# A change to a kernel

A Trainium2 kernel in raw Bass. Each change is traced through the code before it is run; then its result is given, and at the end why.

## The inputs

From the reference program:

~~~python
D_MODEL = 1024
BATCH = 1
SEQ = 512
DEPTH = 1
GDN_HEADS = 8
GDN_DK = 128
GDN_DV = 128
SSD_HEADS = 16
SSD_HEADDIM = 64
SSD_GROUPS = 2
SSD_STATE = 128
CONV_K = 4
CHUNK = 64
D_FF = 2816
FFN_CONV_K = 3
EPS = 1e-6
GDN_QK = GDN_HEADS * GDN_DK
GDN_V = GDN_HEADS * GDN_DV
SSD_D = SSD_HEADS * SSD_HEADDIM
SSD_BC = SSD_GROUPS * SSD_STATE
SSD_HPG = SSD_HEADS // SSD_GROUPS
MIX_WIDTH = GDN_V + SSD_D
GDN_CONV_CH = 2 * GDN_QK + GDN_V
SSD_CONV_CH = SSD_D + 2 * SSD_BC
IN_SPLITS = (GDN_QK, GDN_QK, GDN_V, GDN_V, GDN_HEADS, GDN_HEADS,
             SSD_D, SSD_D, SSD_BC, SSD_BC, SSD_HEADS)
D_IN_PROJ = sum(IN_SPLITS)
GRID_W = 64
CTX_LEN = 256
N_FOURIER_GROUPS = 4
FOURIER_GROUP_DIM = 128
FOURIER_WIDTH = N_FOURIER_GROUPS * FOURIER_GROUP_DIM
NA_HEADS = 8
HEAD_DIM = 64
NA_WIDTH = NA_HEADS * HEAD_DIM
IN_WIDTH = FOURIER_WIDTH + 3 * NA_WIDTH
WIN_ROWS = 8
WIN_COLS = 16
N_BRANCHES = 2
D_FF_2 = 4 * D_MODEL
ROPE_THETA = 10000.0
NORM_EPS = 1e-6
N_MOD = 6
def setup_inputs(seed=0):
    out = dict(first_inputs(seed))
    for name, value in second_inputs(seed + 1).items():
        if name != "x":
            out[name + "_2"] = value
    return out
def setup_inputs(seed=0):
    import zlib
    import numpy as np
    out = dict(_drawn_inputs(seed))
    spreads = {}
    factors = {'ssd_conv_b': 2.96,
     'ffn_conv_b': 3.436,
     'ctx_2': 4.15,
     'norm1_g_2': 8.0,
     'norm2_g_2': 12.384,
     'q_norm_g_2': 8.0,
     'k_norm_g_2': 8.0,
     'rpb_2': 8.0}
    for name, (base, spread) in spreads.items():
        noise = np.random.default_rng([zlib.crc32(name.encode()), seed]).standard_normal(out[name].shape)
        drawn = base * np.exp(spread * noise) if base else spread * noise
        out[name] = __import__('jax').numpy.asarray(drawn.astype(out[name].dtype))
    for name, factor in factors.items():
        out[name] = (out[name] * factor).astype(out[name].dtype)
    return out
~~~

## The kernel

This version passes the check below. Parts that the changes do not touch are left out, as marked.

~~~python
from contextlib import ExitStack
import concourse.bass as bass
import numpy as np
from concourse import mybir
F32 = mybir.dt.float32
F32R = mybir.dt.float32r
U32 = mybir.dt.uint32
ACT = mybir.ActivationFunctionType
ALU = mybir.AluOpType
AX = mybir.AxisListType
ds = bass.ds
P = 128
T = 512
NT = T // P
D = 1024
KD = D // P
H = 8
HS = 16
PD = 64
CH = 36
Q0, K0, V0, X0, B0, C0 = 0, 8, 16, 24, 32, 34
FF = 22
MF = 32
NADA = 48
EPS = 1e-6
LEVELS = 7
NEG = -1e30
GRID = 64
AH_ = 8
DH = 64
CTX = 256
NKEY = T + CTX
CONV_N = 0
Z_N = CONV_N + CH
WO_N = Z_N + 16
UP_N = WO_N + 16
DN_N = UP_N + 2 * FF + NADA
PR_N = DN_N + FF
GT_N = PR_N + 16
FA_N = GT_N + 16
# ... lines 41 to 43 left out
END_N = M2_N + MF
# ... lines 45 to 70 left out
def transforms():
    i = np.arange(T)
    ang = 2 * np.pi * (np.outer(i, i) % T) / T
    scale = (T * P) ** -0.5
    return np.stack([np.cos(ang) * scale, -np.sin(ang) * scale]).astype(np.float32)
IDENT, UPPER, ONES, NEGM, LEVEL = 0, P, 2 * P, 3 * P, 4 * P
COLMASK = LEVEL + 2 * LEVELS * P
DFT = COLMASK + GRID
COS = DFT + 2 * P
SIN = COS + NT * 32
FLIP = SIN + NT * 32
NCST = FLIP + P
FT_ = 0
X1_ = 0
FF_ = 4096
MR_ = 15360
M_ = CH * T
XN_ = M_
STG_ = M_ + 4096
LVL_ = STG_ + 640
CT_ = LVL_ + 1792
HT_ = CT_ + 1024
WB_ = M_ + 4096
YT_ = WB_ + 1024
F_, QK_, V_ = 4096, 6144, 11264
R1_ = 14336
QT_, KT_, C2_ = 22528, 24576, 27648
MT_ = 6144
M1_ = 4096
ARENA = 28800
QE_, R_, TT_, NM_, PP_, NW_, VN_, SD_, SS_ = (M_ + 1024 * i for i in range(9))
AP_, APT_, AG_, AO_ = R1_, R1_ + 2 * NKEY, R1_ + 4 * NKEY, R1_ + 4 * NKEY + 2048
BANKS = [[(4, 0), (5, 0), (6, 0), (7, 0)],
         [(0, 1), (1, 2), (2, 3), (3, 4), (4, 5), (5, 6)],
         [(6, 7), (7, 8), (0, 9), (1, 10), (2, 11), (3, 12)]]
STAGED = [96, 77, 96, 88, 80]
CONSTS, PARAMS = 2, 22
JK_ = 4096
QS_ = 28224
def program(nc, a, cst, dft, gmod, gpad, out):
    ctx = ExitStack()
    with ctx:
        def sb(name, shape, dt=F32):
            return ctx.enter_context(nc.sbuf_tensor(name, shape, dt))
        S = {}
        def sem(name):
            if name not in S:
                S[name] = ctx.enter_context(nc.semaphore(name))
            return S[name]
        WH = sb("w_high", [P, 2, 1024], F32R)
        WL = sb("w_low", [P, 2, 1024], F32R)
        AH = sb("act_high", [P, 4, 512], F32R)
        AL = sb("act_low", [P, 4, 512], F32R)
        HH = sb("h_high", [P, KD, T], F32R)
        HL = sb("h_low", [P, KD, T], F32R)
        SH = sb("small_w_high", [P, KD, 32], F32R)
        SL = sb("small_w_low", [P, KD, 32], F32R)
        CD4 = sb("cond_parts", [P, KD, 4], F32R)
        RAW = sb("w_raw", [P, 4, 1024])
        C1 = sb("masks", [P, 512])
        LV = sb("level_masks", [P, 2 * LEVELS, P], mybir.dt.uint8)
        PAR = sb("params", [P, 5, P])
        CW = sb("conv_params", [P, 5 * CH])
        A = sb("arena", [P, ARENA])
        PS = ctx.enter_context(nc.psum_tensor("acc", [P, 8, 512], F32))
        PSF = PS[:, :, :].rearrange("p a b -> p (a b)")
        small_at = [0]
        SM = sb("small", [P, 1600])
        def small(*shape):
            n = int(np.prod(shape))
            v = SM[:, small_at[0]:small_at[0] + n]
            small_at[0] += n
            assert small_at[0] <= 1600
            if len(shape) == 2:
                return v.rearrange("p (a b) -> p a b", b=shape[1])
            if len(shape) == 3:
                return v.rearrange("p (a b c) -> p a b c", b=shape[1], c=shape[2])
            return v
        def arena(at, *shape):
            v = A[:, at:at + int(np.prod(shape))]
            if len(shape) == 2:
                return v.rearrange("p (a b) -> p a b", b=shape[1])
            if len(shape) == 3:
                return v.rearrange("p (a b c) -> p a b c", b=shape[1], c=shape[2])
            return v
        IDN, UPR, ONE, NGM = (C1[:, k * P:(k + 1) * P] for k in range(4))
        FLP = UPR
        FT = arena(FT_, CH, T)
        XN = arena(XN_, NT, D)
        STG = arena(STG_, 5, P)
        LVF = arena(LVL_, 2 * LEVELS * P)
        CT = arena(CT_, 2, T)
        HT = arena(HT_, 2, T)
        WB = arena(WB_, D)
        YT = arena(YT_, D)
        X1 = arena(X1_, NT, D)
        FFT = arena(FF_, FF, T)
        MR = A[0:4, MR_:MR_ + 6 * D]
# ... lines 169 to 203 left out
        smax = small(AH_ * NT)
# ... lines 205 to 208 left out
        GT_T = arena(YT_, T)
        ssum = small(AH_ * NT)
        srec = small(AH_ * NT)
# ... lines 212 to 222 left out
        def blocks(eng, n, body, whole=0):
            full = n // 4 - whole
            if full > 1:
                with eng.Fori(0, full) as g:
                    for j in range(4):
                        body(g, j)
            else:
                full = 0
            for g in range(full, (n + 3) // 4):
                for j in range(min(4, n - 4 * g)):
                    body(g, j)
        def up_groups(eng, body):
            with eng.Fori(0, FF // 4) as cg:
                for i in range(4):
                    for j in range(4):
                        body(4 * cg + i, i, j, cg)
            for i in range(FF % 4):
                for j in range(4):
                    body(FF // 4 * 4 + i, i, j, FF // 4)
        def parts(n):
            if n % 4 < 2:
                return [WH[:, n % 2, :], WL[:, n % 2, :]]
            r = slice(2 * (n % 2), 2 * (n % 2) + 2)
            return [v[:, r, :].rearrange("p a b -> p (a b)") for v in (AH, AL)]
        block = ctx.enter_context(nc.Block())
        def up_to(v, n):
            return v.unsqueeze(2).to_broadcast([P, n, P])
        def each(v, n):
            return v.unsqueeze(1).to_broadcast([P, n, v.shape[1]])
        @block.sync
        def _(sp):
            for t in range(NT):
                sp.dma_start(XN[:, t, :], x_rows[t]).then_inc(sem(f"x_in{t}"), 16)
            def load(g, off, src, shape):
                sp.wait_ge(sem("w_low"), 4 * g + off + 1)
                dst = RAW[:, off % 4, :]
                if shape is not None:
                    dst = dst.rearrange("p (k c) -> p k c", c=shape)
                sp.dma_start(dst, src).then_inc(sem(f"w_in{off % 4}"), 16)
            def columns(n0, first, view, w=P, step=1):
                def body(g, j):
                    load(g, n0 + j, view[:, :, ds(first + g * (4 * w) + j * w, w)], w)
                return body
            def rows(n0, view):
                v = view.rearrange("(k p) n -> k p n", p=P)
                def body(g, j):
                    load(g, n0 + j, v[4 * g + j], None)
                return body
            blocks(sp, X0, columns(CONV_N, 0, w_in_v))
            blocks(sp, CH - X0, columns(CONV_N + X0, 5136, w_in_v))
# ... lines 273 to 276 left out
            def up(q, i, j, cg):
                if j < 2:
                    load(q, UP_N + j, w_up_v[:, :, ds(q * P + j * (FF * P), P)], P)
                else:
                    k = 2 * i + j - 2
                    load(q, UP_N + j, ada_rows[k * P:(k + 1) * P, ds(cg * D, D)], None)
# ... lines 283 to 303 left out
        def _(pe):
            def products(out_, wh, wl, xh, xl, start, stop):
                pe.matmul(out_, wh, xh, start=start, stop=False)
                pe.matmul(out_, wh, xl, start=False, stop=False)
                return pe.matmul(out_, wl, xh, start=False, stop=stop)
            def split_ready(g, off):
                pe.wait_ge(sem("w_low"), 4 * g + off + 1 + 4)
            def column_block(g, off, bank, xh, xl, n=T, first=None):
                split_ready(g, off)
                s = off % 2
                for k in range(KD):
                    if first is not None:
                        pe.wait_ge(sem("n_low"), first + k + 1)
                    c = slice(k * P, (k + 1) * P)
                    m = products(PS[:, bank, 0:n], WH[:, s, c], WL[:, s, c], xh[:, k, :], xl[:, k, :],
                                 k == 0, k == KD - 1)
                m.then_inc(sem("w_used"), 1)
# ... lines 321 to 334 left out
                def body(g, j, first=False, last=False):
                    row_block(g, n0 + j, j, a0, first and j == 0, last)
# ... lines 337 to 351 left out
            def turn(job, x, nt, tiles):
                pe.wait_ge(sem("n_x"), tiles + nt)
                for k in range(KD):
                    if 8 * job + k > 3:
                        pe.wait_ge(sem("n_low"), 8 * job + k - 3)
                    for t in range(nt):
                        m = pe.transpose(PS[:, 4 + k % 4, t * P:(t + 1) * P],
                                         x[:, t, k * P:(k + 1) * P], IDN)
                    m.then_inc(sem("n_turned"), 1)
# ... lines 361 to 368 left out
            def conv(g, j):
                pe.wait_ge(sem("conv_step"), 3 * (4 * g + j) + 3)
                column_block(g, CONV_N + j, j, HH, HL,
                             first=0 if isinstance(g, int) and g == 0 else None)
# ... lines 373 to 398 left out
            def four(q):
                return range(4 * q, 4 * q + 4)
            for c in range(NT):
                tc = slice(c * P, (c + 1) * P)
                def tile(at, h):
                    return arena(at + h * P, P)
# ... lines 405 to 522 left out
            def gated(g, j):
                pe.wait_ge(sem("z_step"), 4 * g + j + 1)
                column_block(g, Z_N + j, j, HH, HL)
# ... lines 526 to 535 left out
            def modulation(q, j, k):
                split_ready(q, UP_N + j)
                wh, wl = parts(j)
                for v in range(2):
                    vc = slice(v * 512, (v + 1) * 512)
                    pe.matmul(PS[0:4, 4 + v, :], CD4[:, k, :], wh[:, vc], start=k == 0, stop=False)
                    m = pe.matmul(PS[0:4, 4 + v, :], CD4[:, k, :], wl[:, vc], start=False,
                                  stop=k == KD - 1)
                m.then_inc(sem("w_used"), 1)
            def ffn(q, i, j, cg):
                if j < 2:
                    pe.wait_ge(sem("ffn_step"), 5 * q + [2, 4][j])
                    column_block(q, UP_N + j, j, HH, HL)
                else:
                    if i == 0 and j == 2:
                        pe.wait_ge(sem("mod_rows"), cg + 1)
                    modulation(q, j, 2 * i + j - 2)
# ... lines 553 to 568 left out
            XH = AH[:, :, :].rearrange("p a b -> p (a b)").rearrange("p (k t) -> p k t", t=CTX)
            XL = AL[:, :, :].rearrange("p a b -> p (a b)").rearrange("p (k t) -> p k t", t=CTX)
# ... lines 571 to 590 left out
            CD = arena(C2_ + GRID, 2 * P)
            V12 = arena(R1_, NT, 4, 2 * P)
            CSN = arena(R1_ + 4096, 2, NT, T)
# ... lines 594 to 604 left out
            for gr in range(4):
                for kt in range(NT):
                    for v in range(2):
                        m = pe.matmul(PS[:, 4 + gr, :], V12[:, kt, gr, v * P:(v + 1) * P],
                                      CSN[:, v, kt, :], start=kt == 0 and v == 0,
                                      stop=kt == NT - 1 and v == 1)
                m.then_inc(sem("f_done"), 1)
            QKt = arena(QK_, 10, 4, P)
            for i in range(10):
                pe.wait_ge(sem("qk_ready"), i + 1)
                if i > 3:
                    pe.wait_ge(sem("qk_turned_out"), i - 3)
                for f in range(4):
                    m = pe.transpose(PS[:, i % 4, f * P:(f + 1) * P], QKt[:, i, f, :], IDN)
                m.then_inc(sem("qk_turned"), 1)
            QT = arena(QT_, 4, T)
            KT = arena(KT_, 4, NKEY)
            V = arena(V_, 6, T)
            pe.wait_ge(sem("qk_turned_out"), 10)
            pe.wait_ge(sem("f_out"), 4)
            def scores(i):
                h, t = divmod(i, NT)
                r = slice(DH * (h % 2), DH * (h % 2) + DH)
                if i > 1:
                    pe.wait_ge(sem("at_o_out"), i - 1)
                pe.wait_ge(sem("bias_ready"), h + 1)
                pe.matmul(PS[:, 2 * (i % 2), :], FLP,
                          arena(AG_ + (h % 2) * 1024 + (7 - 2 * t) * GRID, T), start=True, stop=False)
                pe.matmul(PS[:, 2 * (i % 2), :], QT[r, h // 2, t * P:(t + 1) * P], KT[r, h // 2, 0:T],
                          start=False, stop=True)
                pe.matmul(PS[:, 2 * (i % 2) + 1, 0:CTX], QT[r, h // 2, t * P:(t + 1) * P],
                          KT[r, h // 2, T:NKEY], start=True, stop=True).then_inc(sem("at_scores"), 1)
            scores(0)
            for i in range(AH_ * NT):
                if i + 1 < AH_ * NT:
                    scores(i + 1)
                pe.wait_ge(sem("at_exp"), i + 1)
                if i > 1:
                    pe.wait_ge(sem("at_p_out"), 2 * (i - 1))
                for kt in range(6):
                    m = pe.transpose(PS[:, 4 + 2 * (i % 2) + kt // 4, (kt % 4) * P:(kt % 4 + 1) * P],
                                     arena(AP_ + (i % 2) * NKEY + kt * P, P), IDN)
                m.then_inc(sem("at_p_turned"), 1)
                pe.wait_ge(sem("at_p_out"), 2 * (i + 1))
                h = i // NT
                for kt in range(6):
                    m = pe.matmul(PS[:, 2 * (i % 2) + 1, 384:384 + DH],
                                  arena(APT_ + (i % 2) * NKEY + kt * P, P),
                                  V[:, kt, h * DH:(h + 1) * DH], start=kt == 0, stop=kt == 5)
                m.then_inc(sem("at_o"), 1)
            pe.wait_ge(sem("at_o_out"), AH_ * NT)
            for f in range(4):
                for t in range(NT):
                    m = pe.transpose(PS[:, 4 + f, t * P:(t + 1) * P],
                                     arena(AO_ + t * 512 + f * P, P), IDN)
                m.then_inc(sem("at_turned"), 1)
            def gate(g, j):
                pe.wait_ge(sem("gate_out"), 4 * g + j + 1)
                column_block(g, GT_N + j, j, HH, HL)
            blocks(pe, 16, gate)
            pe.wait_ge(sem("at_turned_out"), 4)
            pe.wait_ge(sem("gate_out"), 20)
            for b in range(4):
                for v in range(2):
                    n = FA_N + 2 * b + v
                    split_ready(0, n)
                    if b == 0:
                        pe.wait_ge(sem("branch_low"), 4 * (v + 1))
                    for mm in range(2):
                        if v == 0 and b:
                            pe.wait_ge(sem("merge_out"), 2 * b + mm - 1)
                        for k in range(4):
                            wc = slice(k * 256 + mm * P, k * 256 + mm * P + P)
                            xh = HH[:, k, :] if v else AH[:, k, :]
                            xl = HL[:, k, :] if v else AL[:, k, :]
                            m = products(PS[:, 2 * mm + v, :], WH[:, n % 2, wc], WL[:, n % 2, wc],
                                         xh, xl, k == 0, k == 3)
# ... lines 682 to 685 left out
            def mlp(g, j):
                pe.wait_ge(sem("mlp_out"), 4 * g + j + 1)
                column_block(g, M1_N + j, j, HH, HL,
                             first=32 if isinstance(g, int) and g == 0 and j == 0 else None)
            for j in range(4):
                mlp(0, j)
# ... lines 692 to 697 left out
        def _(act):
# ... lines 699 to 701 left out
            def par(dst, src):
                act.dma_start(dst, src).then_inc(sem("params_in"), 16)
            def as_rows(name, taps=False):
                v = a[name][0]
                return v.rearrange("k (t p) -> (k t) p", p=P) if taps else v.rearrange("(t p) -> t p", p=P)
# ... lines 707 to 728 left out
            def split(g, off):
                act.wait_ge(sem(f"w_in{off % 4}"), 16 * g + 16 * (off // 4 + 1))
                act.wait_ge(sem("w_used"), 4 * g + off + 1)
                f(WH[:, off % 2, :], RAW[:, off % 4, :], ACT.Copy).then_inc(sem("w_high"), 1)
            def used(g, off):
                act.wait_ge(sem("w_used"), 4 * g + off + 1 + 2)
            def act_split(g, j, a0, n0, src):
                act.wait_ge(sem("w_used"), 4 * g + j + n0 - 4 + 1 + 2)
                f(AH[:, (a0 + j) % 4, :], src[:, 4 * g + j, :], ACT.Copy).then_inc(sem("a_high"), 1)
            def norm(job, x, nt, tiles, ready):
                for t in range(nt):
                    if len(ready) == 2:
                        act.wait_ge(sem(ready[0]), ready[1] + t)
                    else:
                        act.wait_ge(sem(f"{ready[0]}{t}"), 16)
                    junk = arena(JK_, NT, D) if job in (0, 3) else XN
                    f(junk[:, t, :], x[:, t, :], ACT.Square,
                      accum_out=sumsq[:, tiles + t:tiles + t + 1]).then_inc(sem("n_square"), 1)
            def norm_high(job, nt):
                hh = HH if job != 3 else AH[:, :, :].rearrange("p a b -> p (a b)")\
                    .rearrange("p (k t) -> p k t", t=CTX)
                for k in range(KD):
                    act.wait_ge(sem("n_value"), 8 * job + k + 1)
                    f(hh[:, k, :], HT[:, k % 2, 0:nt * P], ACT.Copy).then_inc(sem("n_high"), 1)
            def down(n0, a0, n, src, ready):
                for j in range(2):
                    act.wait_ge(sem(ready[0]), ready[1](j))
                    act_split(0, j, a0, n0, src)
                def body(g, j):
                    if not isinstance(g, int) or 4 * g + j + 2 < n:
                        act.wait_ge(sem(ready[0]), ready[1](4 * g + j + 2))
                        act_split(g + (j + 2) // 4, (j + 2) % 4, a0, n0, src)
                    if not isinstance(g, int) or n0 + 4 * g + j + 2 < END_N:
                        split(g, n0 + j + 2)
                blocks(act, n, body, whole=1)
# ... lines 764 to 768 left out
            act.wait_ge(sem("cond"), 2)
            f(CD4[:, :, 0:2], cond, ACT.Copy).then_inc(sem("small_high"), 1)
            f(SH[:, :, :], small_w, ACT.Copy).then_inc(sem("small_high"), 1)
            split(0, 0)
            split(0, 1)
            norm_high(0, NT)
            def conv(g, j):
                i = 4 * g + j
                split(g, CONV_N + j + 2)
                used(g, CONV_N + j)
                f(CT[:, j % 2, :], PS[:, j, :], ACT.Copy, scale=CW[:, ds(3 * CH + i, 1)])\
                    .then_inc(sem("tap"), 1)
                act.wait_ge(sem("conv_step"), 12 + 3 * i + 3)
                f(FT[:, i, :], CT[:, j % 2, :], ACT.Silu, bias=CW[:, ds(4 * CH + i, 1)])\
                    .then_inc(sem("conv_out"), 1)
# ... lines 784 to 790 left out
            act.wait_ge(sem("sp_abs"), 1)
            f(sp_e, sp_e, ACT.Exp, scale=-1.0).then_inc(sem("sp_exp"), 1)
            f(nega, head_log, ACT.Exp).then_inc(sem("sp_exp"), 1)
            f(beta, proj[:, :, 0:8], ACT.Exp, scale=-1.0).then_inc(sem("sp_exp"), 1)
            act.wait_ge(sem("cum_out"), 1)
            f(ecum, ncum, ACT.Exp, scale=-1.0).then_inc(sem("cum_exp"), 1)
            f(edec, edec, ACT.Exp).then_inc(sem("cum_exp"), 1)
            f(etot, PS[:, 5, 0:96].rearrange("p (a b) -> p a b", b=24), ACT.Exp).then_inc(sem("cum_exp"), 1)
            def four(q):
                return range(4 * q, 4 * q + 4)
            def tiles(at, q):
                return arena(at + q * 512, 512)
            for c in range(NT):
# ... lines 804 to 810 left out
                for level in range(1, LEVELS):
                    u = 2 * (c * (LEVELS - 1) + level - 1) + 1
                    for q in range(2):
# ... lines 814 to 816 left out
                        else:
                            act.wait_ge(sem("d_tnt"), u - 2 + q)
                        f(tiles(PP_, q), PS[:, 2 + q, :], ACT.Copy).then_inc(sem("d_nt_out"), 1)
                for q in range(2):
                    act.wait_ge(sem("d_w"), 2 * c + q + 1)
                    f(tiles(NW_, q), PS[:, 4 + q, :], ACT.Copy, scale=-1.0).then_inc(sem("d_w_out"), 1)
                for q in range(2):
                    act.wait_ge(sem("d_new"), 2 * c + q + 1)
                    f(tiles(VN_, q), PS[:, 6 + q, :], ACT.Copy).then_inc(sem("d_new_out"), 1)
                for q in range(2):
                    act.wait_ge(sem("d_o"), 2 * c + q + 1)
                    f(tiles(PP_, q), tiles(R_, q), ACT.Square).then_inc(sem("d_o_square"), 1)
                for q in range(2):
                    act.wait_ge(sem("d_o_turned"), 2 * c + q + 1)
                    f(FT[:, Q0 + 4 * q:Q0 + 4 * q + 4, tc], PS[:, 6 + q, :].rearrange("p (h t) -> p h t", t=P),
                      ACT.Copy, scale=PAR[:, 1, 68:69]).then_inc(sem("d_o_out"), 1)
                act.wait_ge(sem("s_turned"), c + 1)
                f(arena(NW_, 2 * P), PS[:, 2, 0:2 * P], ACT.Copy).then_inc(sem("s_b_out"), 1)
                for g in range(2):
                    act.wait_ge(sem("s_arg"), 2 * c + g + 1)
# ... lines 837 to 841 left out
                    f(FT[:, X0 + 4 * g:X0 + 4 * g + 4, tc], PS[:, g, :].rearrange("p (h t) -> p h t", t=P),
                      ACT.Copy).then_inc(sem("y_turned_out"), 1)
            act.preload_act_table_set("silu_and_others")
            def gated(g, j):
                split(g, Z_N + j + 2)
                used(g, Z_N + j)
                act.wait_ge(sem("z_step"), 4 * g + j + 1)
                f(arena(R_ + j * T, T), PS[:, j, :], ACT.Silu).then_inc(sem("z_silu"), 1)
            def gated_s(g, j):
                gated(g, j)
                i = 4 * g + j
                act.wait_ge(sem("z_step"), i + 5)
                f(arena(NM_ + i * T, T), FT[:, X0 + i, :], ACT.Square).then_inc(sem("y_square"), 1)
# ... lines 855 to 873 left out
            def squares(n0, count, tiles_):
                used(0, n0 + count - 1)
                for t in range(NT):
                    f(XN[:, t, :], PS[:, 2 * t:2 * t + 2, :].rearrange("p a b -> p (a b)"), ACT.Square,
                      accum_out=sumsq2[:, tiles_ + t:tiles_ + t + 1]).then_inc(sem("p_square"), 1)
            squares(WO_N, 16, 0)
            norm(1, X1, NT, 4, ("x_res", 1))
            norm_high(1, NT)
            act.preload_act_table_set("silu_and_others")
            def up_split(q, j):
                act.wait_ge(sem(f"w_in{j % 4}"), 16 * q + 16 * ((UP_N + j) // 4 + 1))
                act.wait_ge(sem("w_used"), 4 * q + UP_N + j + (0 if j % 4 > 1 else -1))
                f(parts(j)[0], RAW[:, j % 4, :], ACT.Copy).then_inc(sem("w_high"), 1)
            def ffn(q, i, j, cg):
                up_split(q, j + 3)
                if j < 2:
                    used(q, UP_N + j)
                if j == 0:
                    f(CT[:, 0, :], PS[:, 0, :], ACT.Copy, scale=PAR[:, 3, ds(q, 1)])\
                        .then_inc(sem("ffn_tap"), 1)
                    act.wait_ge(sem("ffn_step"), 5 * q + 5 + 2)
                    f(GT_T, CT[:, 0, :], ACT.Silu, bias=PAR[:, 3, ds(q + 44, 1)]).then_inc(sem("ffn_gate"), 1)
                elif j == 1:
                    f(CT[:, 1, :], PS[:, 1, :], ACT.Identity, scale=PAR[:, 3, ds(q + 22, 1)],
                      bias=PAR[:, 3, ds(q + 66, 1)]).then_inc(sem("ffn_tap"), 1)
                elif i == 3 and j == 3:
                    mod_rows(q, j, cg)
            def mod_rows(q, j, cg):
                used(q, UP_N + j)
                f(MR[:, ds(cg * D, D)], PS[0:4, 4:6, :].rearrange("p a b -> p (a b)"), ACT.Copy)\
                    .then_inc(sem("mod_rows"), 1)
# ... lines 905 to 932 left out
            for j in range(4):
                split(0, PR_N + j + 2)
                used(0, PR_N + j)
                f(arena(F_ + j * T, T), PS[:, j, :], ACT.Copy).then_inc(sem("pr_out"), 1)
            for part in range(3):
                for b in range(4):
                    split(0, PR_N + 4 + 4 * part + b + 2)
                used(0, PR_N + 4 + 4 * part + 3)
                for i in range(4 if part == 0 else 6):
                    at = [QK_, QK_ + 4 * T, V_][part] + i * T
                    f(arena(at, T), PS[:, BANKS[part][i][0], :], ACT.Copy).then_inc(sem("pr_out"), 1)
            for i in range(8):
                t, u = divmod(i, 2)
                act.wait_ge(sem("f_mix"), i + 1)
                f(arena(R1_ + t * 1024 + u * 512, 512), PS[:, 2 * (t % 2) + u, :], ACT.Copy)\
                    .then_inc(sem("f_mix_out"), 1)
            for gr in range(4):
                act.wait_ge(sem("f_done"), gr + 1)
                f(arena(F_ + gr * T, T), PS[:, 4 + gr, :], ACT.Copy).then_inc(sem("f_out"), 1)
            QT = arena(QT_, 4, T)
            KT = arena(KT_, 4, NKEY)
            for i in range(10):
                act.wait_ge(sem("qk_turned"), i + 1)
                src = PS[:, i % 4, :].rearrange("p (h t) -> p h t", t=P)
                dst = QT[:, :, i * P:(i + 1) * P] if i < 4 else KT[:, :, (i - 4) * P:(i - 3) * P]
                f(dst, src, ACT.Copy).then_inc(sem("qk_turned_out"), 1)
            act.preload_act_table_set("exp_and_others")
            for i in range(AH_ * NT):
                act.wait_ge(sem("at_max"), i + 1)
                if i > 1:
                    act.wait_ge(sem("at_p_turned"), i - 1)
                b = 2 * (i % 2)
                f(arena(AP_ + (i % 2) * NKEY, NKEY), PSF[:, b * 512:b * 512 + NKEY], ACT.Exp,
                  bias=smax[:, i:i + 1], accum_out=ssum[:, i:i + 1]).then_inc(sem("at_exp"), 1)
                act.wait_ge(sem("at_p_turned"), i + 1)
                if i > 1:
                    act.wait_ge(sem("at_o"), i - 1)
                f(arena(APT_ + (i % 2) * NKEY + T, CTX), PS[:, 5 + 2 * (i % 2), 0:CTX], ACT.Copy)\
                    .then_inc(sem("at_p_out"), 1)
            for t4 in range(4):
                act.wait_ge(sem("at_turned"), t4 + 1)
                f(QT[:, t4, :], PS[:, 4 + t4, :], ACT.Copy).then_inc(sem("at_turned_out"), 1)
            act.preload_act_table_set("sigmoid_and_others")
            def gate(g, j):
                split(g, GT_N + j + 2)
                used(g, GT_N + j)
                f(arena(R1_, 16, T)[:, 4 * g + j, :], PS[:, j, :], ACT.Sigmoid).then_inc(sem("gate_out"), 1)
            for k in range(4):
                f(AH[:, k, :], arena(F_ + k * T, T), ACT.Copy).then_inc(sem("branch_high"), 1)
            blocks(act, 16, gate)
            for k in range(4):
                f(HH[:, k, :], QT[:, k, :], ACT.Copy).then_inc(sem("branch_high"), 1)
            for n in range(8):
                split(0, FA_N + n + 2)
            used(0, W2_N - 1)
            act.wait_ge(sem("gmod_out"), 32)
            act.dma_start(WB, gmod[0:1, :].to_broadcast([P, D])).then_inc(sem("wb_in"), 16)
            down(W2_N, W2_A, 8, arena(MT_, 8, T), ("merge_out", lambda k: k + 1 if isinstance(k, int) else 8))
            act.preload_act_table_set("exp_and_others")
            norm(4, X1, NT, 14, ("x_res", 9))
            act.dma_start(WB, gmod[1:2, :].to_broadcast([P, D])).then_inc(sem("wb_in"), 16)
            norm_high(4, NT)
            def mlp(g, j):
                split(g, M1_N + j + 2)
                used(g, M1_N + j)
                act.wait_ge(sem("mlp_out"), 4 * g + j + 3)
                f(CT[:, j % 2, :], PS[:, j, :], ACT.Relu).then_inc(sem("mlp_relu"), 1)
# ... lines 1000 to 1002 left out
        def _(dve):
            tt, ts, stt = dve.tensor_tensor, dve.tensor_scalar, dve.scalar_tensor_tensor
            own = [0]
            def step(ins):
                own[0] += 1
                ins.then_inc(sem("dve_own"), 1)
                dve.wait_ge(sem("dve_own"), own[0])
# ... lines 1010 to 1019 left out
            def split(g, off):
                dve.wait_ge(sem("w_high"), 4 * g + off + 1)
                tt(WL[:, off % 2, :], RAW[:, off % 4, :], WH[:, off % 2, :].bitcast(F32),
                   ALU.subtract).then_inc(sem("w_low"), 1)
            def used(g, off):
                dve.wait_ge(sem("w_used"), 4 * g + off + 1 + 2)
            def act_split(g, j, a0, src):
                dve.wait_ge(sem("a_high"), 4 * g + j + a0 + 1)
                r = (a0 + j) % 4
                tt(AL[:, r, :], src[:, 4 * g + j, :], AH[:, r, :].bitcast(F32), ALU.subtract)\
                    .then_inc(sem("a_low"), 1)
            def scaled(job, x, xn, nt, tiles):
                for t in range(nt):
                    dve.wait_ge(sem("n_rstd"), tiles + t + 1)
                    ts(xn[:, t, :], x[:, t, :], rstd[:, tiles + t:tiles + t + 1], None, ALU.mult)\
                        .then_inc(sem("n_x"), 1)
# ... lines 1036 to 1040 left out
                def low(k):
                    dve.wait_ge(sem("n_high"), 8 * job + k + 1)
                    tt(hl[:, k, :], HT[:, k % 2, 0:nt * P], hh[:, k, :].bitcast(F32), ALU.subtract)\
                        .then_inc(sem("n_low"), 1)
# ... lines 1045 to 1057 left out
            def down(n0, a0, n, src):
                for j in range(2):
                    act_split(0, j, a0, src)
                def body(g, j):
                    if not isinstance(g, int) or 4 * g + j + 2 < n:
                        act_split(g + (j + 2) // 4, (j + 2) % 4, a0, src)
                    if not isinstance(g, int) or n0 + 4 * g + j + 2 < END_N:
                        split(g, n0 + j + 2)
                blocks(dve, n, body, whole=1)
# ... lines 1067 to 1092 left out
            tt(CD4[:, :, 2:4], cond, CD4[:, :, 0:2].bitcast(F32), ALU.subtract)
            tt(join, IDN[0:4, 0:2], IDN[0:4, 2:4], ALU.add).then_inc(sem("join_ready"), 1)
            tt(SL[:, :, :], small_w, SH[:, :, :].bitcast(F32), ALU.subtract).then_inc(sem("small_low"), 1)
            split(0, 1)
            norm_low(0, NT, lambda k: PAR[:, 1, 60 + k:61 + k])
            def conv(g, j):
                i = 4 * g + j
                split(g, CONV_N + j + 2)
                for k in range(3):
                    lag = k + 1
                    if k == 0:
                        dve.wait_ge(sem("tap"), i + 1)
                    else:
                        dve.wait_ge(sem("conv_step"), 12 + 3 * i + k)
                    o = CT[:, j % 2, lag:T]
                    stt(o, PS[:, j, 0:T - lag], CW[:, ds((3 - lag) * CH + i, 1)], o, ALU.mult, ALU.add)\
                        .then_inc(sem("conv_step"), 1)
# ... lines 1110 to 1129 left out
            step(ts(beta, beta, 1.0, None, ALU.add))
            dve.reciprocal(beta, beta).then_inc(sem("logdec_ready"), 1)
            dve.wait_ge(sem("logdec_ready"), 1)
            dve.wait_ge(sem("cum_done"), 1)
# ... lines 1134 to 1148 left out
            step(tt(rq2, qkr[:, :, 0:8], qkr[:, :, 0:8], ALU.mult))
            ts(rq2, rq2, 1.0 / P, None, ALU.mult).then_inc(sem("scales_ready"), 1)
            dve.wait_ge(sem("scales_ready"), 1)
            dve.wait_ge(sem("levels_in"), 1)
            def four(q):
                return range(4 * q, 4 * q + 4)
            def tiles(at, q):
                return arena(at + q * 512, 4, P)
            def bank(b):
                return PS[:, b, :].rearrange("p (h t) -> p h t", t=P)
            def heads(v, c, q):
                return up_to(v[:, c, 4 * q:4 * q + 4], 4)
            for c in range(NT):
# ... lines 1162 to 1207 left out
                for q in range(2):
# ... lines 1209 to 1211 left out
                    step(tt(oss[:, c, hs], oss[:, c, hs], rq2[:, c, hs], ALU.mult))
                    ts(oss[:, c, hs], oss[:, c, hs], EPS, None, ALU.add).then_inc(sem("o_eps"), 1)
                for q in range(2):
                    hs = slice(4 * q, 4 * q + 4)
# ... lines 1216 to 1220 left out
                def wide(v, lo):
                    return v[:, c, lo:lo + HS].unsqueeze(2).to_broadcast([P, HS, PD])
# ... lines 1223 to 1241 left out
                    def rate(v):
                        return v[:, c, 8 + 8 * g:16 + 8 * g].unsqueeze(2).to_broadcast([P, 8, PD])
                    def whole(b):
                        return PS[:, b, :].rearrange("p (h d) -> p h d", d=PD)
# ... lines 1246 to 1254 left out
            def gated(g, j):
                split(g, Z_N + j + 2)
                dve.wait_ge(sem("z_silu"), 4 * g + j + 1)
                i = 4 * g + j
                src, dst = (X0 + i, X0 + i) if i < 8 else (i - 8, i + 8)
                tt(FT[:, dst, :], FT[:, src, :], arena(R_ + j * T, T), ALU.mult).then_inc(sem("z_step"), 1)
# ... lines 1261 to 1272 left out
            def up_split(q, j):
                dve.wait_ge(sem("w_high"), 4 * q + UP_N + j + 1)
                wh, wl = parts(j)
                tt(wl, RAW[:, j % 4, :], wh.bitcast(F32), ALU.subtract).then_inc(sem("w_low"), 1)
# ... lines 1277 to 1305 left out
            XC = arena(QT_, 2, D)
# ... lines 1307 to 1312 left out
            QK = arena(QK_, 10, AH_, DH)
            COS = arena(C2_ + 320, NT, 2, 16)
            SIN = arena(C2_ + 448, NT, 2, 16)
# ... lines 1316 to 1319 left out
            for i in range(10):
                step(tt(sq, QK[:, i], QK[:, i], ALU.mult))
                step(dve.tensor_reduce(qkss[:, i, :], sq, AX.X, ALU.add))
                ts(qkss[:, i, :], qkss[:, i, :], 1.0 / DH, EPS, ALU.mult, ALU.add).then_inc(sem("qk_ms"), 1)
            for i in range(10):
                gain = qkg[:, 0:DH] if i < 4 else qkg[:, DH:2 * DH]
                dve.wait_ge(sem("qk_rstd"), i + 1)
                step(tt(QK[:, i], QK[:, i], qkrs[:, i, :].unsqueeze(2).to_broadcast([P, AH_, DH]), ALU.mult))
                m = tt(QK[:, i], QK[:, i], gain.unsqueeze(1).to_broadcast([P, AH_, DH]), ALU.mult)
                if i < 8:
                    step(m)
                    v = QK[:, i].rearrange("p h (a s d) -> p h a s d", a=2, s=2)
                    x0, x1 = v[:, :, :, 0, :], v[:, :, :, 1, :]
                    cs, sn = (w[:, i % 4].unsqueeze(1).to_broadcast([P, AH_, 2, 16]) for w in (COS, SIN))
                    a0 = arena(QS_, AH_, 32).rearrange("p h (a d) -> p h a d", a=2)
                    a1 = arena(QS_ + 256, AH_, 32).rearrange("p h (a d) -> p h a d", a=2)
                    tt(a0, x0, sn, ALU.mult)
                    step(tt(a1, x1, sn, ALU.mult))
                    step(tt(x0, x0, cs, ALU.mult))
                    step(tt(x1, x1, cs, ALU.mult))
                    tt(x0, x0, a1, ALU.subtract)
                    m = tt(x1, x1, a0, ALU.add)
                m.then_inc(sem("qk_ready"), 1)
            for i in range(AH_ * NT + 1):
                if i < AH_ * NT:
                    h, t = divmod(i, NT)
                    b = 2 * (i % 2)
                    dve.wait_ge(sem("at_scores"), i + 1)
                    dve.tensor_reduce(smax[:, i:i + 1], PSF[:, b * 512:b * 512 + NKEY], AX.X, ALU.max,
                                      negate=True).then_inc(sem("at_max"), 1)
                if i:
                    k = i - 1
                    h, t = divmod(k, NT)
                    dve.wait_ge(sem("at_p_turned"), k + 1)
                    if k > 1:
                        dve.wait_ge(sem("at_o"), k - 1)
                    dve.tensor_copy(arena(APT_ + (k % 2) * NKEY, T), PS[:, 4 + 2 * (k % 2), :])\
                        .then_inc(sem("at_p_out"), 1)
                    step(dve.reciprocal(srec[:, k:k + 1], ssum[:, k:k + 1]))
                    dve.wait_ge(sem("at_o"), k + 1)
                    ts(arena(AO_ + t * 512 + h * DH, DH), PS[:, 2 * (k % 2) + 1, 384:384 + DH],
                       srec[:, k:k + 1], None, ALU.mult).then_inc(sem("at_o_out"), 1)
            for k in range(4):
                dve.wait_ge(sem("branch_high"), k + 1)
                tt(AL[:, k, :], arena(F_ + k * T, T), AH[:, k, :].bitcast(F32), ALU.subtract)\
                    .then_inc(sem("branch_low"), 1)
            def gate(g, j):
                split(g, GT_N + j + 2)
            blocks(dve, 16, gate)
            for k in range(4):
                dve.wait_ge(sem("branch_high"), k + 5)
                tt(HL[:, k, :], arena(QT_, 4, T)[:, k, :], HH[:, k, :].bitcast(F32), ALU.subtract)\
                    .then_inc(sem("branch_low"), 1)
            G = arena(R1_, 16, T)
            MT = arena(MT_, 8, T)
# ... lines 1375 to 1391 left out
            def mlp(g, j):
                split(g, M1_N + j + 2)
                dve.wait_ge(sem("mlp_relu"), 4 * g + j + 1)
                tt(M1[:, 4 * g + j, :], CT[:, j % 2, :], CT[:, j % 2, :], ALU.mult)\
                    .then_inc(sem("mlp_out"), 1)
# ... lines 1397 to 1402 left out
            def step(ins):
                own[0] += 1
                ins.then_inc(sem("pool_own"), 1)
                pool.wait_ge(sem("pool_own"), own[0])
            def rstds(tiles, n):
                for t in range(tiles, tiles + n):
                    pool.wait_ge(sem("n_square"), t + 1)
                    step(pool.tensor_scalar(meansq[:, t:t + 1], sumsq[:, t:t + 1], 1.0 / D, EPS,
                                            ALU.mult, ALU.add))
                    pool.tensor_tensor(rstd[:, t:t + 1], meansq[:, t:t + 1], half[:, 0:1], ALU.pow)\
                        .then_inc(sem("n_rstd"), 1)
            def rstds2(tiles):
                for t in range(tiles, tiles + 4):
                    pool.wait_ge(sem("p_square"), t + 1)
                    step(pool.tensor_scalar(meansq2[:, t:t + 1], sumsq2[:, t:t + 1], 1.0 / D, EPS,
                                            ALU.mult, ALU.add))
                    pool.tensor_tensor(rstd2[:, t:t + 1], meansq2[:, t:t + 1], half[:, 0:1], ALU.pow)\
                        .then_inc(sem("p_rstd"), 1)
# ... lines 1421 to 1469 left out
NAMES = ["x", "pre_mix_norm", "w_in", "gdn_conv_w", "gdn_a_log", "gdn_dt_bias", "gdn_norm_w",
# ... lines 1471 to 1475 left out
def kernel(**inputs):
# ... lines 1477 to 1480 left out
    for name in NAMES:
        arrays[name] = np.ascontiguousarray(inputs[name])
        a[name] = nc.dram_tensor(name, arrays[name].shape, F32, kind="ExternalInput").ap()
    for name, v in (("constants", constants()), ("transforms", transforms())):
        arrays[name] = v
        a[name] = nc.dram_tensor(name, v.shape, F32, kind="ExternalInput").ap()
    gmod = nc.dram_tensor("modulation_rows", (2, D), F32, kind="Internal").ap()
    gpad = nc.dram_tensor("padded_bias", (AH_, 15, P), F32, kind="Internal").ap()
    out = nc.dram_tensor("result", (1, T, D), F32, kind="ExternalOutput").ap()
# ... lines 1490 to 1492 left out
~~~

## The check

Each version is built for the chip and then run in the instruction-level simulator with its race detector on. The run must end, and the outputs must be finite and agree with the reference within bounds. A version can fail by a data race, a semaphore race, a deadlock, NaN or inf, wrong values, a read of memory that it has not written, or a refusal by the build. The simulator fills memory that was never written with NaN and refuses most reads of bytes that still belong to an earlier tile.

## Change 1, to the kernel above

~~~diff
--- before.py
+++ after.py
@@ -99,7 +99,7 @@
 M1_ = 4096
 ARENA = 28800
 QE_, R_, TT_, NM_, PP_, NW_, VN_, SD_, SS_ = (M_ + 1024 * i for i in range(9))
-AP_, APT_, AG_, AO_ = R1_, R1_ + 2 * NKEY, R1_ + 4 * NKEY, R1_ + 4 * NKEY + 2048
+AP_, AG_, APT_ = QK_, R1_, R1_ + 2048
 BANKS = [[(4, 0), (5, 0), (6, 0), (7, 0)],
          [(0, 1), (1, 2), (2, 3), (3, 4), (4, 5), (5, 6)],
          [(6, 7), (7, 8), (0, 9), (1, 10), (2, 11), (3, 12)]]
@@ -244,6 +244,13 @@
                 return [WH[:, n % 2, :], WL[:, n % 2, :]]
             r = slice(2 * (n % 2), 2 * (n % 2) + 2)
             return [v[:, r, :].rearrange("p a b -> p (a b)") for v in (AH, AL)]
+        def probs(i):
+            return arena(AP_ + (i % 2) * NKEY, NKEY)
+        def probs_t(h):
+            return arena(APT_ + (h % 2) * 6 * T, 6, T)
+        def turned(i):
+            b = i % 2
+            return PS[:, 4 + 2 * b, :], PS[:, 5, b * CTX:(b + 1) * CTX]
         block = ctx.enter_context(nc.Block())
         def up_to(v, n):
             return v.unsqueeze(2).to_broadcast([P, n, P])
@@ -626,7 +633,7 @@
                 h, t = divmod(i, NT)
                 r = slice(DH * (h % 2), DH * (h % 2) + DH)
                 if i > 1:
-                    pe.wait_ge(sem("at_o_out"), i - 1)
+                    pe.wait_ge(sem("at_exp"), i - 1)
                 pe.wait_ge(sem("bias_ready"), h + 1)
                 pe.matmul(PS[:, 2 * (i % 2), :], FLP,
                           arena(AG_ + (h % 2) * 1024 + (7 - 2 * t) * GRID, T), start=True, stop=False)
@@ -634,35 +641,37 @@
                           start=False, stop=True)
                 pe.matmul(PS[:, 2 * (i % 2) + 1, 0:CTX], QT[r, h // 2, t * P:(t + 1) * P],
                           KT[r, h // 2, T:NKEY], start=True, stop=True).then_inc(sem("at_scores"), 1)
+            def values(h):
+                pe.wait_ge(sem("at_main_out"), NT * (h + 1))
+                pe.wait_ge(sem("at_ctx_out"), NT * (h + 1))
+                if h:
+                    pe.wait_ge(sem("at_o_out"), h)
+                r = slice(DH * (h % 2), DH * (h % 2) + DH)
+                for kt in range(6):
+                    m = pe.matmul(PS[r, 7, :], V[:, kt, h * DH:(h + 1) * DH], probs_t(h)[:, kt, :],
+                                  start=kt == 0, stop=kt == 5)
+                m.then_inc(sem("at_o"), 1)
             scores(0)
             for i in range(AH_ * NT):
                 if i + 1 < AH_ * NT:
                     scores(i + 1)
-                pe.wait_ge(sem("at_exp"), i + 1)
+                pe.wait_ge(sem("at_scaled"), i + 1)
                 if i > 1:
-                    pe.wait_ge(sem("at_p_out"), 2 * (i - 1))
+                    pe.wait_ge(sem("at_main_out"), i - 1)
+                main, side = turned(i)
                 for kt in range(6):
-                    m = pe.transpose(PS[:, 4 + 2 * (i % 2) + kt // 4, (kt % 4) * P:(kt % 4 + 1) * P],
-                                     arena(AP_ + (i % 2) * NKEY + kt * P, P), IDN)
+                    if kt == 4 and i:
+                        pe.wait_ge(sem("at_ctx_out"), i)
+                    o = main[:, kt * P:(kt + 1) * P] if kt < 4 else side[:, (kt - 4) * P:(kt - 3) * P]
+                    m = pe.transpose(o, probs(i)[:, kt * P:(kt + 1) * P], IDN)
                 m.then_inc(sem("at_p_turned"), 1)
-                pe.wait_ge(sem("at_p_out"), 2 * (i + 1))
-                h = i // NT
-                for kt in range(6):
-                    m = pe.matmul(PS[:, 2 * (i % 2) + 1, 384:384 + DH],
-                                  arena(APT_ + (i % 2) * NKEY + kt * P, P),
-                                  V[:, kt, h * DH:(h + 1) * DH], start=kt == 0, stop=kt == 5)
-                m.then_inc(sem("at_o"), 1)
-            pe.wait_ge(sem("at_o_out"), AH_ * NT)
-            for f in range(4):
-                for t in range(NT):
-                    m = pe.transpose(PS[:, 4 + f, t * P:(t + 1) * P],
-                                     arena(AO_ + t * 512 + f * P, P), IDN)
-                m.then_inc(sem("at_turned"), 1)
+                if i and i % NT == 0:
+                    values(i // NT - 1)
+            values(AH_ - 1)
             def gate(g, j):
                 pe.wait_ge(sem("gate_out"), 4 * g + j + 1)
                 column_block(g, GT_N + j, j, HH, HL)
             blocks(pe, 16, gate)
-            pe.wait_ge(sem("at_turned_out"), 4)
             pe.wait_ge(sem("gate_out"), 20)
             for b in range(4):
                 for v in range(2):
@@ -957,21 +966,31 @@
                 dst = QT[:, :, i * P:(i + 1) * P] if i < 4 else KT[:, :, (i - 4) * P:(i - 3) * P]
                 f(dst, src, ACT.Copy).then_inc(sem("qk_turned_out"), 1)
             act.preload_act_table_set("exp_and_others")
+            def side_out(i):
+                h, t = divmod(i, NT)
+                act.wait_ge(sem("at_p_turned"), i + 1)
+                if h > 1:
+                    act.wait_ge(sem("at_o"), h - 1)
+                f(probs_t(h)[:, 4:6, t * P:(t + 1) * P], turned(i)[1].rearrange("p (a b) -> p a b", b=P),
+                  ACT.Copy).then_inc(sem("at_ctx_out"), 1)
+            def head_out(h):
+                act.wait_ge(sem("at_o"), h + 1)
+                r = slice(DH * (h % 2), DH * (h % 2) + DH)
+                f(QT[r, h // 2, :], PS[r, 7, :], ACT.Copy).then_inc(sem("at_o_out"), 1)
             for i in range(AH_ * NT):
                 act.wait_ge(sem("at_max"), i + 1)
                 if i > 1:
                     act.wait_ge(sem("at_p_turned"), i - 1)
                 b = 2 * (i % 2)
-                f(arena(AP_ + (i % 2) * NKEY, NKEY), PSF[:, b * 512:b * 512 + NKEY], ACT.Exp,
-                  bias=smax[:, i:i + 1], accum_out=ssum[:, i:i + 1]).then_inc(sem("at_exp"), 1)
-                act.wait_ge(sem("at_p_turned"), i + 1)
-                if i > 1:
-                    act.wait_ge(sem("at_o"), i - 1)
-                f(arena(APT_ + (i % 2) * NKEY + T, CTX), PS[:, 5 + 2 * (i % 2), 0:CTX], ACT.Copy)\
-                    .then_inc(sem("at_p_out"), 1)
-            for t4 in range(4):
-                act.wait_ge(sem("at_turned"), t4 + 1)
-                f(QT[:, t4, :], PS[:, 4 + t4, :], ACT.Copy).then_inc(sem("at_turned_out"), 1)
+                f(probs(i), PSF[:, b * 512:b * 512 + NKEY], ACT.Exp, bias=smax[:, i:i + 1],
+                  accum_out=ssum[:, i:i + 1]).then_inc(sem("at_exp"), 1)
+                if i:
+                    side_out(i - 1)
+                if i > NT and i % NT == 1:
+                    head_out(i // NT - 1)
+            side_out(AH_ * NT - 1)
+            head_out(AH_ - 1)
+            act.wait_ge(sem("at_o_out"), AH_)
             act.preload_act_table_set("sigmoid_and_others")
             def gate(g, j):
                 split(g, GT_N + j + 2)
@@ -1340,25 +1359,26 @@
                     tt(x0, x0, a1, ALU.subtract)
                     m = tt(x1, x1, a0, ALU.add)
                 m.then_inc(sem("qk_ready"), 1)
-            for i in range(AH_ * NT + 1):
+            for i in range(AH_ * NT + 2):
+                if 0 < i < AH_ * NT + 1:
+                    k = i - 1
+                    dve.wait_ge(sem("at_exp"), k + 1)
+                    step(dve.reciprocal(srec[:, k:k + 1], ssum[:, k:k + 1]))
+                    ts(probs(k), probs(k), srec[:, k:k + 1], None, ALU.mult).then_inc(sem("at_scaled"), 1)
                 if i < AH_ * NT:
-                    h, t = divmod(i, NT)
                     b = 2 * (i % 2)
                     dve.wait_ge(sem("at_scores"), i + 1)
                     dve.tensor_reduce(smax[:, i:i + 1], PSF[:, b * 512:b * 512 + NKEY], AX.X, ALU.max,
                                       negate=True).then_inc(sem("at_max"), 1)
-                if i:
-                    k = i - 1
+                if i > 1:
+                    k = i - 2
                     h, t = divmod(k, NT)
                     dve.wait_ge(sem("at_p_turned"), k + 1)
-                    if k > 1:
-                        dve.wait_ge(sem("at_o"), k - 1)
-                    dve.tensor_copy(arena(APT_ + (k % 2) * NKEY, T), PS[:, 4 + 2 * (k % 2), :])\
-                        .then_inc(sem("at_p_out"), 1)
-                    step(dve.reciprocal(srec[:, k:k + 1], ssum[:, k:k + 1]))
-                    dve.wait_ge(sem("at_o"), k + 1)
-                    ts(arena(AO_ + t * 512 + h * DH, DH), PS[:, 2 * (k % 2) + 1, 384:384 + DH],
-                       srec[:, k:k + 1], None, ALU.mult).then_inc(sem("at_o_out"), 1)
+                    if h > 1:
+                        dve.wait_ge(sem("at_o"), h - 1)
+                    dve.tensor_copy(probs_t(h)[:, 0:4, t * P:(t + 1) * P],
+                                    turned(k)[0].rearrange("p (a b) -> p a b", b=P))\
+                        .then_inc(sem("at_main_out"), 1)
             for k in range(4):
                 dve.wait_ge(sem("branch_high"), k + 1)
                 tt(AL[:, k, :], arena(F_ + k * T, T), AH[:, k, :].bitcast(F32), ALU.subtract)\
~~~

### Trace

1. The diff, hunk by hunk.
- Offsets: `AP_` moves to `QK_`, `AG_` to `R1_`, `APT_` to `R1_ + 2048`. `AO_` disappears.
- New helpers `probs`, `probs_t` and `turned` name the probability pair, a per-head `[6, T]` transposed buffer, and PSUM banks 4/6 plus halves of bank 5.
- PE `scores`: the bank reuse wait becomes `at_exp`.
- PE loop: new `values(h)` into bank 7. Transposes wait on `at_scaled`, `at_main_out` and `at_ctx_out`. The final transposes and the `at_turned_out` wait go.
- ACT: `side_out` and `head_out` replace the context copy and the four QT copies.
- DVE: normalises `probs` in place before the transpose; the main copy trails by two trips.

2. Does the arena fit?
- `QK_` is 6144 and `probs` takes 2·768 = 1536, so 6144–7680, inside the 5120-word QK block that ends at `V_` = 11264.
- V is 11264–14336. `AG_` is 14336–16384.
- `APT_` is 16384 plus 2·6·512 = 6144, ending at 22528, which is exactly `QT_`.
- Nothing live overlaps.

3. Is old data still needed there? The first exp writes over QK tiles 0–2. PE reaches `scores(0)` only after `pe.wait_ge(sem("qk_turned_out"), 10)`, so all ten QK transposes are over, and exp follows scores through `at_max`. The APT area lies over V12 and CSN, whose readers are the `f_done` matmuls. PE also waits `f_out` 4 before scores, and the copies into APT follow later transposes. Ordered.

4. The bias DMA into `AG_` is in left-out lines. The old range 17408–19456 overlapped the last V12 tile and the first CSN tiles, both read by every `f_done` group. The new range lies wholly in V12, read by the same groups, so a wait sufficient for the old place covers the new one. Which semaphore guards reloading a head's half is not printed, and no guess is made.

5. Scores banks. `scores(i)` writes banks 0,1 or 2,3 and waits `at_exp` ≥ i-1, that is, exp(i-2).
- For i=2 it waits 1: exp 0 has read bank 0 and columns 0:256 of bank 1.
- The reduce of i-2 precedes that exp by `at_max`.
- The old output columns 384: of bank 1/3 are unused now, so no third reader needs a wait. Closed.

6. First trips, looking for a cycle.
- PE issues scores 0, 1, then waits `at_scaled` 1.
- DVE trip 0 reduces 0. ACT exp 0. DVE trip 1 waits `at_exp` 1, scales 0, reduces 1 (`at_scores` 2 already issued).
- PE transposes 0, then issues scores 2 (`at_exp` 1 met).
- ACT exp 1, then `side_out(0)` on `at_p_turned` 1.
- DVE trip 2 scales 1, reduces 2 with `at_scores` 3, copies main 0.
- PE trip 1 waits `at_scaled` 2 and, at kt=4, `at_ctx_out` 1. Both arrive.
- PE trip 2 waits `at_main_out` 1, given by DVE trip 2.

7. Does a head boundary stall? At PE trip 4 the order is scores 5, transposes 4, `values(0)`.
- `values(0)` needs `at_main_out` 4 and `at_ctx_out` 4.
- DVE trip 5 waits `at_exp` 5, scales 4, reduces 5 (scores 5 was issued before `values`), then copies main 3: count 4.
- ACT trip 4 runs exp 4 and `side_out(3)`: count 4.
- ACT trip 5 runs exp 5 (`at_max` 6, `at_p_turned` 4), `side_out(4)` (`at_p_turned` 5, already issued), then `head_out(0)` on `at_o` 1.
- No edge returns to `values(0)`.

8. A middle boundary: trip 8, `values(1)`. It needs `at_main_out` 8 (DVE trip 9, copy 7), `at_ctx_out` 8 (ACT trip 8) and `at_o_out` 1 (ACT trip 5). DVE trip 10 copies k=8, h=2, waiting `at_o` ≥ 1 before overwriting half 0 of `probs_t`; that is values(0). `side_out(8)` carries the same wait. No early overwrite.

9. The end.
- DVE runs 34 trips: trip 32 scales 31 and copies 30, trip 33 copies 31, giving `at_main_out` 32.
- ACT ends with `side_out(31)`, `at_ctx_out` 32.
- ACT trip 29 is the last `head_out` inside the loop, h = 29//4-1 = 6, after `values(6)` at PE trip 28. That gives `at_o_out` 7, which `values(7)` needs.
- `head_out(7)` makes 8, and `act.wait_ge(sem("at_o_out"), AH_)` is met.

10. PSUM conflicts. The Trainium skill's PSUM page counts any two engines in one bank and quadrant as a collision, even on disjoint columns.
- Bank 5 is shared by both parities, so a transpose into one half could meet ACT reading the other. `if kt == 4 and i: pe.wait_ge(sem("at_ctx_out"), i)` waits for side_out(i-1).
- Bank 4/6: `at_main_out` ≥ i-1 means copy i-2 is out.
- Bank 7: `values(h)` waits `at_o_out` h, so the head h-1 read is done; ACT reads only after `at_o`.
- First use of 4–7 follows `f_out` 4.

11. Probabilities in SBUF. Exp i overwrites `probs(i-2)` after `at_p_turned` ≥ i-1, which follows its scaling by `at_scaled`. `ssum` arrives with `at_exp`; `srec` passes through `step`, which waits on completion before the multiply. The in-place multiply has identical source and destination.

12. Is the arithmetic the same? `values` contracts 128 keys: stationary V `[128, 64]`, moving `probs_t[:, kt, :]` `[128, 512]`, output 64×512, one bank. Main tiles 0–3 and side tiles 4–5 fill all six kt for each t*P. Scaling rows by 1/sum before the product equals scaling after. Head h lands in partitions 64·(h%2) of `QT[:, h//2]`, the same feature order the old AO transposes gave.

13. Legality of an output at partition 64: the TensorE page says the column tile follows the output's start partition, 64 being allowed. `start=kt == 0` clears only the quadrants written. ACT reads and writes the same partition range, and all PSUM data is fp32.

14. Does overwriting QT harm later scores? Slot `QT[r, h//2]` is read only by scores of head h, all issued on PE before `values(h)`, and ACT waits `at_o` h+1.

15. Removed waits downstream.
- PE gate blocks write banks 0–3 after `values(7)`, whose main and context waits follow exp 31.
- ACT gate outputs overwrite AG and APT after `at_o` 8.
- HH is copied from QT after `at_o_out` 8; PE then waits `branch_low` 8, which implies it, covering the lost `at_turned_out` wait.

16. Weighing: no fault on the printed lines. The riskiest new access is the shared bank 5, closed by the `at_ctx_out` wait at kt 4. What remains open is whether an unseen line counts on the old `at_o` totals. Forecast: the version should pass.

Verdict before the run: it passes the check (chance of passing: 82 in 100).

### Result

The version passed the check.

## Why change 1 passed

A near version failed with a data race:

~~~text
PsumBankConflict: PSUM bank conflict (core 0): PE WRITE(acc) and the earlier Activation READ(acc) both use PSUM bank 5, partitions 0-31, and nothing orders them: the earlier instruction is Activation instruction #761 and engine PE is only synchronized with Activation instructions through #760.
Prior Instruction I-7845 : ACT Activation wait:S[at_p_turned]>=1 out=[dt.float32@arena_set+18432:[[28800, 128], [512, 2], [1, 128]]] in=[dt.float32@acc_set+2560:[[4096, 128], [1, 256]], 0, 1, 0] func=ActivationFunctionType.Copy  update:S[at_ctx_out]++1
[cut]
~~~

From that version to this one:

~~~diff
--- before.py
+++ after.py
@@ -659,7 +659,8 @@
                 if i > 1:
                     pe.wait_ge(sem("at_main_out"), i - 1)
-                    pe.wait_ge(sem("at_ctx_out"), i - 1)
                 main, side = turned(i)
                 for kt in range(6):
+                    if kt == 4 and i:
+                        pe.wait_ge(sem("at_ctx_out"), i)
                     o = main[:, kt * P:(kt + 1) * P] if kt < 4 else side[:, (kt - 4) * P:(kt - 3) * P]
                     m = pe.transpose(o, probs(i)[:, kt * P:(kt + 1) * P], IDN)
~~~

The easiest place to break is PSUM bank 5. `turned` now returns `PS[:, 5, b * CTX:(b + 1) * CTX]`, so both parities of the context transposes share one bank, while the main parts alternate between banks 4 and 6. ACT reads one half in `side_out(i - 1)` while PE turns to the other half for trip i. The columns are disjoint, but the Trainium skill's PSUM page states the rule that decides the case: two engines in one bank and quadrant collide whatever bytes they touch.

The line that holds is `if kt == 4 and i: pe.wait_ge(sem("at_ctx_out"), i)`. It asks for `side_out(i - 1)` itself, and only before the first write to bank 5.

The near version waited for `i - 1`, under `if i > 1`. At i = 1 it had no context wait. Its message names PSUM bank 5, partitions 0-31, and as the earlier read I-7845, the ACT Copy of 256 columns at 2560 that waits `at_p_turned` >= 1: `side_out(0)`. PE was synchronized with Activation only through #760, and that copy is #761.

The kernel before gave each parity its own bank, 5 or 7, and `at_p_out`, which the trip before had already waited for at `2 * i`, guarded its reuse. On a chip, not run.

The trace in hindsight. Step 10 decided it: it took the two halves of bank 5 as one bank and named the `at_ctx_out` wait at `kt == 4`. Steps 6 to 9 tie the semaphore counts to trips, and they recount correctly.

Step 3 is false in a detail: "The first exp writes over QK tiles 0–2". One exp writes 768 words, which is tile 0 and half of tile 1 (512 words each); the first two exps together reach tile 2.

Step 4 rested on left-out lines for the bias DMA. The pass settles that doubt for the simulator, as it does the doubt in step 16 about old `at_o` totals.

To carry over. When a change packs two double-buffer halves into one PSUM bank, check that the next write into the bank waits for the immediately preceding read of the other half, since the ordering goes by bank and quadrant, not by columns.
